# A change to a kernel

A Trainium2 kernel in raw Bass. Each change is traced through the code before it is run; then its result is given, and at the end why.

## The inputs

From the reference program:

~~~python
D_MODEL = 1024
BATCH = 1
SEQ = 512
DEPTH = 2
CHUNK = 64
Q_BLOCK = 128
EPS = 1e-6
NEG_INF = -1e30
MLA_HEADS = 8
QK_NOPE = 64
QK_ROPE = 32
V_HEAD = 64
Q_LORA = 256
KV_LORA = 128
ROPE_THETA = 10000.0
MLA_WIDTH = MLA_HEADS * V_HEAD
POOL_WINDOWS = (2, 4, 8, 16)
POOL_GROUPS = 4
POOL_GROUP_DIM = 64
POOL_WIDTH = POOL_GROUPS * POOL_GROUP_DIM
POOL_MAX_WIN = 16
SGU_BLOCK = 128
SGU_GROUPS = 4
SGU_GROUP_DIM = 64
SGU_WIDTH = SGU_GROUPS * SGU_GROUP_DIM
CONV_K = 3
CONV_WIDTH = 256
N_BRANCH = 4
D_FF = ((8 * D_MODEL + 3 * 256 - 1) // (3 * 256)) * 256
IN_SIZES = (Q_LORA, KV_LORA, QK_ROPE, POOL_WIDTH, SGU_WIDTH, SGU_WIDTH,
            CONV_WIDTH, CONV_WIDTH, CONV_WIDTH, N_BRANCH * D_MODEL)
IN_WIDTH = sum(IN_SIZES)
DEPTH_2 = 1
GRID_W = 64
CTX_LEN = 256
NA_HEADS = 8
NA_HEAD_DIM = 64
NA_WIN_ROWS = 8
NA_WIN_COLS = 16
GLA_HEADS = 4
GLA_DK = 64
GLA_DV = 128
GLA_GATE_RANK = 16
GLA_GATE_TAU = 16.0
GLA_LOG_ALPHA_MIN = -1.0
GLA_CHUNK = 64
N_MOD = 6
def setup_inputs(seed=0):
    out = dict(first_inputs(seed))
    for name, value in second_inputs(seed + 1).items():
        if name != "x":
            out[name + "_2"] = value
    return out
def setup_inputs(seed=0):
    import zlib
    import numpy as np
    out = dict(_drawn_inputs(seed))
    spreads = {}
    factors = {'g_cq': 7.263,
     'g_ckv': 4.575,
     'ctx_2': 5.787,
     'c_ctx_2': 3.493,
     'b_mod_2': 6.276,
     'norm1_g_2': 8.0,
     'norm2_g_2': 8.0,
     'na_q_norm_g_2': 8.0,
     'na_k_norm_g_2': 8.0,
     'na_rpb_2': 8.0,
     'gla_w_alpha_2': 6.223,
     'gla_b_alpha_2': 4.224,
     'gla_norm_g_2': 8.0,
     'w_branch_na_2': 2.981}
    for name, (base, spread) in spreads.items():
        noise = np.random.default_rng([zlib.crc32(name.encode()), seed]).standard_normal(out[name].shape)
        drawn = base * np.exp(spread * noise) if base else spread * noise
        out[name] = __import__('jax').numpy.asarray(drawn.astype(out[name].dtype))
    for name, factor in factors.items():
        out[name] = (out[name] * factor).astype(out[name].dtype)
    return out
~~~

## The kernel

This version passes the check below. Parts that the changes do not touch are left out, as marked.

~~~python
import numpy as np
import concourse.bass as bass
from concourse import mybir
from contextlib import ExitStack
F32 = mybir.dt.float32
F32R = mybir.dt.float32r
ALU = mybir.AluOpType
ACT = mybir.ActivationFunctionType
AXX = mybir.AxisListType.X
P, S, D, KT, TT = 128, 512, 1024, 8, 4
DEPTH, HEADS, FT, CTX = 2, 8, 22, 256
EPS = 1e-6
SCALE_MLA = (64 + 32) ** -0.5
BL = 140
B_CQ, B_KR, B_PIN, B_SU, B_SV, B_CVC, B_CVX, B_CVB = 0, (3, 5), (4, 6), 7, 9, 11, 13, 16
B_UQN, B_UQR, B_UKV, B_HEAD, B_BRA, B_OUT, B_FFN, B_DOWN = 15, 18, 19, 20, 52, 64, 72, 116
# ... lines 17 to 75 left out
class Count:
# ... lines 77 to 83 left out
    def enter(self, reg, per):
        self.outer.append((self.base, self.n, per))
        self.base, self.n = self.base + self.n + per * reg, 0
    def leave(self, rounds):
        base, n, per = self.outer.pop()
        assert self.n == per, (self.sem, self.n, per)
        self.base, self.n = base, n + per * rounds
def build(nc, io):
    NB = io["weights"].shape[0]
    ctx = ExitStack()
    with ctx:
        top = [((nc.sbuf_base + 63) // 64) * 64]
        def at(name, shape, offset, dt=F32):
# ... lines 97 to 105 left out
        act_hi, act_lo = keep("act_hi", [P, KT, S], F32R), keep("act_lo", [P, KT, S], F32R)
        w_raw = keep("w_raw", [P, 2, 1024])
        w_hi, w_lo = keep("w_hi", [P, 2, 1024], F32R), keep("w_lo", [P, 2, 1024], F32R)
        tmp = keep("tmp", [P, 4, S])
# ... lines 110 to 118 left out
        one = keep("one", [P, 8])
# ... lines 120 to 158 left out
        gate = late("gate", [P, 3, S])
# ... lines 160 to 166 left out
        rows, rows_pos = region(phase)
# ... lines 168 to 176 left out
        rstd_row, root_row = squares
# ... lines 178 to 227 left out
        bank = [ctx.enter_context(nc.psum_tensor(f"bank{i}", [P, 512], F32)) for i in range(8)]
# ... lines 229 to 233 left out
        hi_split, blocks_split, blocks_done = sem("hi_split"), sem("blocks_split"), sem("blocks_done")
        bank_free = [sem(f"bank_free{b}") for b in range(8)]
# ... lines 236 to 239 left out
        t_ready, hi_ready, lo_ready = sem("t_ready"), sem("hi_ready"), sem("lo_ready")
# ... lines 241 to 287 left out
        def _(sp):
            weights = io["weights"]
            mods = io["mods"]
            def load(b, j):
                sp.wait_ge(blocks_split, b + 1)
                sp.dma_start(w_raw[:, j, :], weights[b]).then_inc(raw_loaded[j], 16)
            for k in range(KT):
                sp.dma_start(resid[:, k, :], io["x"][k]).then_inc(x_loaded[k], 16)
            with sp.Fori(0, DEPTH) as l:
                with sp.Fori(0, B_DOWN // 2) as i:
                    for j in range(2):
                        load(BL * l + 2 * i + j, j)
                with sp.Fori(0, (BL - B_DOWN) // 4) as i:
# ... lines 301 to 309 left out
            with sp.Fori(B2 // 2, NB // 2) as i:
# ... lines 311 to 315 left out
        def _(pool):
            def split(b, j):
                nc.gpsimd.tensor_tensor(w_hi[:, j, :], w_raw[:, j, :], one[:, 0:1].to_broadcast([P, 1024]), ALU.mult)\
                    .then_inc(hi_split, 1)
                pool.wait_ge(hi_split, b + 1)
                nc.gpsimd.tensor_tensor(w_lo[:, j, :], w_raw[:, j, :], w_hi[:, j, :].bitcast(F32),
# ... lines 322 to 328 left out
            with pool.Fori(1, NB // 2) as i:
# ... lines 330 to 338 left out
        def _(pe):
            mm = nc.tensor.matmul
            def product(out, slot, tile, a_hi, a_lo, start, stop):
                w = slice(tile * P, tile * P + P)
                mm(out, w_hi[:, slot, w], a_hi, start=start, stop=False)
                mm(out, w_hi[:, slot, w], a_lo, start=False, stop=False)
                return mm(out, w_lo[:, slot, w], a_hi, start=False, stop=stop)
            def product_tok(out, slot, cols, a_hi, a_lo, start, stop):
                mm(out, a_hi, w_hi[:, slot, cols], start=start, stop=False)
                mm(out, a_lo, w_hi[:, slot, cols], start=False, stop=False)
                return mm(out, a_hi, w_lo[:, slot, cols], start=False, stop=stop)
            def take(b):
                pe.wait_ge(blocks_split, b + 3)
            def free(b, n):
                pe.wait_ge(bank_free[b], n + 1)
# ... lines 354 to 367 left out
            def x_norm_sum(n, k):
                pe.wait_ge(x_sq, 8 * n + k + 1)
                mm(bank[7][:, :], ones, squares[k % 2], start=(k == 0), stop=(k == KT - 1)).then_inc(x_summed, 1)
            def x_norm_sums(n, between=None):
                for k in range(KT):
                    x_norm_sum(n, k)
                    if between is not None:
                        between(k)
            def high_parts(out, slot, tile, rows_hi, rows_lo, start):
                mm(out, w_hi[:, slot, tile * P:tile * P + P], rows_hi, start=start, stop=False)
                mm(out, w_hi[:, slot, tile * P:tile * P + P], rows_lo, start=False, stop=False)
            def low_part(out, slot, tile, rows_hi, stop):
                return mm(out, w_lo[:, slot, tile * P:tile * P + P], rows_hi, start=False, stop=stop)
            def block_product(b, out, slot, rows_hi, rows_lo, ks, start=True, stop=True):
                pe.wait_ge(hi_split, b + 1)
                for t, k in enumerate(ks):
                    high_parts(out, slot, t, rows_hi[:, k, :], rows_lo[:, k, :], start and t == 0)
                take(b)
                for t, k in enumerate(ks):
                    last = low_part(out, slot, t, rows_hi[:, k, :], stop and k == ks[-1])
                last.then_inc(blocks_done, 1)
            def full(b, out, slot):
                block_product(b, out, slot, act_hi, act_lo, range(KT))
            def half_full(b, out, slot, half):
                if half == 0:
                    pe.wait_ge(hi_split, b + 1)
                    for k in range(KT):
                        mm(out, w_hi[:, slot, k * P:k * P + P], act_hi[:, k, :], start=(k == 0), stop=False)
                    for k in range(4):
                        mm(out, w_hi[:, slot, k * P:k * P + P], act_lo[:, k, :], start=False, stop=False)
                else:
                    for k in range(4, KT):
                        mm(out, w_hi[:, slot, k * P:k * P + P], act_lo[:, k, :], start=False, stop=False)
                    take(b)
                    for k in range(KT):
                        last = low_part(out, slot, k, act_hi[:, k, :], k == KT - 1)
                    last.then_inc(blocks_done, 1)
            def first_two(b, outs, lo0, slot, signal=True, norm=None):
                take(b)
                take(b + 1)
                lasts = [None, None]
                for k in range(KT):
                    pe.wait_ge(lo_ready, lo0 + k + 1)
                    for j in range(2):
                        lasts[j] = product(outs[j], (slot + j) % 2, k, act_hi[:, k, :], act_lo[:, k, :], k == 0,
                                           k == KT - 1)
                    if norm is not None:
                        x_norm_sum(norm, k)
# ... lines 416 to 432 stand in the diff
                        for part in range(3):
                            pe.wait_ge(f_lo_ready, f0 + 2 + (16 if part < 2 else FT))
                            block_product(b0 + 2 * FT + 12 * i + 3 * m + part, bank[m][:, :], (3 * m + part + odd) % 2,
                                          f_hi, f_lo, range(8 * part, min(8 * part + 8, FT)), part == 0, part == 2)
            def merging(l, b_bra, which, at, odd=0):
                at_hi, at_lo, _, _, _, _, heads_from = at
                with pe.Fori(0, 2) as i:
                    for pr in range(2):
                        b0 = b_bra + 6 * i + 3 * pr
                        for j in range(2):
                            free(j, which("bra", j, 2 * i + pr, l))
                            full(b_bra + 6 * i + 3 * pr + j, bank[j][:, :], (3 * pr + j + odd) % 2)
                        take(b0 + 2)
                        pe.wait_ge(bank_free[3], which(heads_from, 3, 3, l) + 2)
                        for j in range(2):
                            free(2 + j, which("bra", 2 + j, 2 * i + pr, l))
                            for k in range(4):
                                last = product(bank[2 + j][:, :], (3 * pr + odd) % 2, 4 * j + k, at_hi[:, k, :],
                                               at_lo[:, k, :], k == 0, k == 3)
                            last.then_inc(at_done if j == 0 else blocks_done, 1)
            def w_out(l, b_out, which, at, odd=0):
                _, _, _, _, m_hi, m_lo, _ = at
                for m in range(KT):
                    free(m % 4, which("out", m % 4, m // 4, l))
                    if m == 0:
                        take(b_out)
                        for k in range(KT):
                            pe.wait_ge(mrg_lo_ready, 8 * l + k + 1 + 2)
                            last = product(bank[0][:, :], odd, k, m_hi[:, k, :], m_lo[:, k, :], k == 0, k == KT - 1)
                        last.then_inc(blocks_done, 1)
                    else:
                        block_product(b_out + m, bank[m % 4][:, :], (m + odd) % 2, m_hi, m_lo, range(KT))
            pe.wait_ge(const_loaded, 16)
            x_norm_sums(0)
            with pe.Fori(0, DEPTH) as l:
                def early_bank(u):
                    free(EARLY_BANK[u], use("early", EARLY_BANK[u], EARLY_NTH[u], l))
                    return bank[EARLY_BANK[u]]
                first_two(BL * l + B_CQ, [early_bank(u)[:, :] for u in range(2)], 16 * l, B_CQ)
                full(BL * l + B_CQ + 2, early_bank(2)[:, :], (B_CQ + 2) % 2)
                kr_out = early_bank(3)
                def k_r(half):
                    b = B_KR[half]
                    take(BL * l + b)
                    for t in range(4):
                        last = product(kr_out[:, :], b % 2, t, act_hi[:, 4 * half + t, :],
                                       act_lo[:, 4 * half + t, :], half == 0 and t == 0, half == 1 and t == 3)
                    last.then_inc(blocks_done, 1)
                for u, b in ((4, B_PIN[0]), (5, B_PIN[1]), (6, B_SU), (7, B_SU + 1)):
                    if u < 6:
                        k_r(u - 4)
                    full(BL * l + b, early_bank(u)[:, :], b % 2)
# ... lines 485 to 495 left out
                for half in range(2):
                    take(BL * l + B_SV + half)
                    for tt in range(TT):
                        out = early_bank(8 + tt) if half == 0 else bank[tt]
                        for t in range(4):
                            k = 4 * half + t
                            tok = slice(tt * P, tt * P + P)
                            last = product_tok(out[:, 0:256], (B_SV + half) % 2, slice(t * 256, t * 256 + 256),
                                               act_hi[:, k, tok], act_lo[:, k, tok], k == 0, k == KT - 1)
# ... lines 505 to 510 left out
                for u in range(12, 16):
                    full(BL * l + B_CVC + u - 12, early_bank(u)[:, :], (B_CVC + u - 12) % 2)
                pe.wait_ge(cqn_lo, 3 * l + 3)
                take(BL * l + B_UQN)
                for m in range(4):
                    out = early_bank(16 + m)
                    for k in range(2):
                        last = product(out[:, :], B_UQN % 2, 2 * m + k, br_hi[:, k, :], br_lo[:, k, :], k == 0, k == 1)
                last.then_inc(blocks_done, 1)
                for u in range(20, 22):
                    full(BL * l + B_CVB + u - 20, early_bank(u)[:, :], (B_CVB + u - 20) % 2)
                def q_rope_tile(m):
                    out = early_bank(Q_ROPE_USE[m])
                    for k in range(2):
                        last = product(out[:, :], B_UQR % 2, 2 * m + k, br_hi[:, k, :], br_lo[:, k, :], k == 0, k == 1)
                    last.then_inc(q_rope_done if m < 3 else blocks_done, 1)
                def k_nope_tile(m):
                    product(early_bank(K_NOPE_USE[m])[:, :], B_UKV % 2, m, br_hi[:, 2, :], br_lo[:, 2, :], True, True)\
                        .then_inc(k_nope_done, 1)
                take(BL * l + B_UQR)
                for m in range(3):
                    q_rope_tile(m)
                take(BL * l + B_UKV)
# ... lines 534 to 537 left out
                for tt in range(TT):
                    tok = slice(tt * P, tt * P + P)
                    last = product_tok(early_bank(30 + tt)[:, :], B_UKV % 2, slice(512, 1024), br_hi[:, 2, tok],
# ... lines 541 to 556 left out
                with pe.Fori(0, HEADS // 2) as i:
                    for s in range(2):
                        h = 8 * l + 2 * i + s
                        b0 = BL * l + B_HEAD + 8 * i + 4 * s
                        def nth(b, k):
                            return use("head", b, (2 if b < 3 else 1) * (2 * i + s) + k, l)
                        free(0, nth(0, 0))
                        full(b0, bank[0][:, :], 0)
# ... lines 565 to 576 left out
                        for j in (1, 2):
                            free(j, nth(j, 0))
                            full(b0 + j, bank[j][:, :], j % 2)
# ... lines 580 to 587 left out
                        take(b0 + 3)
                        for j in range(3):
                            free(j, nth(j, 1))
                            for k in range(2):
                                last = product(bank[j][:, :], 1, 2 * j + k, br_hi[:, 2 * j + k, :],
                                               br_lo[:, 2 * j + k, :], k == 0, k == 1)
                            last.then_inc(branch_done if j < 2 else blocks_done, 1)
                    free(3, use("head", 3, i, l))
# ... lines 596 to 606 left out
                ffn(BL * l + B_FFN, 16 * l + 8, lambda b: use("ffn", b, 0, l), lambda b: use("down", b, 0, l), FT * l,
                    norm=2 * l + 1)
# ... lines 609 to 619 left out
            def take_bank(name):
                free(BANK_OF[name], USE_OF[name])
# ... lines 622 to 624 left out
            def context(name_c, slot, lo=False):
                out = take_bank(name_c)
                for k in range(KT):
                    if lo:
                        pe.wait_ge(ctx_lo, k + 1)
                    last = product(out[:, 0:CTX], slot, k, hc_hi[:, k, :], hc_lo[:, k, :], k == 0, k == KT - 1)
# ... lines 631 to 767 left out
            def in_tiles(p):
                pe.wait_ge(qk_ready, 2 * p + 2)
                for d in range(2):
                    c = 2 * d + p
                    decayed = (cum if d == 0 else la)
                    outs = [take_bank(f"att{2 * p + s}_{d}") for s in range(2)]
# ... lines 774 to 781 left out
            def outputs(p):
# ... lines 783 to 786 left out
                outs = [take_bank(f"o{2 * p + s}") for s in range(2)]
                for tt in range(TT):
# ... lines 789 to 792 left out
                    for n in (2 * tt, 2 * tt + 1):
                        for d in range(2):
                            decayed = (cum if d == 0 else la)
                            for s in range(2):
                                rows_s = slice(64 * s, 64 * s + 64)
                                last = mm(outs[s][:, n * 64:n * 64 + 64], states[rows_s, d, n, :],
# ... lines 799 to 832 left out
            def gla_spread(h):
                out = take_bank(f"ob{h}")
                for tt in range(TT):
                    rows = spread[:, 4 * h + tt, :] if h < 2 else o_spread_2[:, 4 * (h - 2) + tt, :]
                    last = mm(out[:, tt * P:tt * P + P], rows, ident, start=True, stop=True)
                part(last)
            def na_scores(n):
# ... lines 840 to 844 left out
                for s in range(2):
                    rows_s, out = slice(64 * s, 64 * s + 64), bank[4 + 2 * (n % 2) + s]
# ... lines 847 to 851 left out
                if b in (0, 3):
                    for s in range(2):
                        rows_s, out = slice(64 * s, 64 * s + 64), bank[4 + 2 * (n % 2) + s]
# ... lines 855 to 857 left out
                for s in range(2):
                    rows_s, out = slice(64 * s, 64 * s + 64), bank[4 + 2 * (n % 2) + s]
# ... lines 860 to 868 left out
            def na_values(n):
                p, b = divmod(n, 4)
                pe.wait_ge(na_prob_t_ready, 2 * n + 2)
                if b == 0:
                    free(3, use_2("na", 3, p, 0))
# ... lines 874 to 879 left out
            def na_gate(p, j, first, last):
                b = B2_NA + NA_GATE[p] + j
                slot, out = b % 2, bank[j][:, :]
                if first == 0:
                    free(j, use_2("na", j, NA_GATE_USE[p] if j == 0 else p, 0))
                    pe.wait_ge(hi_split, b + 1)
                for r in range(first, last):
                    part_, k = divmod(r, KT)
                    w = slice(k * P, k * P + P)
                    if part_ < 2:
                        mm(out, w_hi[:, slot, w], (act_hi if part_ == 0 else act_lo)[:, k, :], start=(r == 0),
                           stop=False)
                    else:
                        if r == 2 * KT:
                            take(b)
                        ins = low_part(out, slot, k, act_hi[:, k, :], k == KT - 1)
                        if k == KT - 1:
                            ins.then_inc(blocks_done, 1)
            def na_branch(p, j, ks):
                b = B2_NA + NA_BRANCH[p]
                to = 0 if j else 2
                if ks[0] == 0:
                    take(b)
                    pe.wait_ge(y_lo_ready, 4)
                    free(to, use_2("na", to, NA_BRANCH_USE[p] if j else p, 0))
                for k in ks:
                    ins = product(bank[to][:, :], b % 2, 4 * j + k, y_hi[:, k, :], y_lo[:, k, :], k == 0, k == 3)
                if ks[-1] == 3:
# ... lines 908 to 966 left out
            ffn(B2_FFN, 16 * DEPTH + 8, lambda b: use_2("ffn", b, 0, 0), lambda b: use_2("down", b, 0, 0), FT * DEPTH,
                B2_FFN % 2)
        @block.scalar
        def _(act):
# ... lines 971 to 973 left out
            def rows_out(n, b0, per):
                run(root[:, 4:5], ones[:, 0:1], ACT.Sqrt)
                for t in range(KT):
                    m = t % 4
                    act.wait_ge(blocks_done, b0 + per * (t + 1))
                    act.wait_ge(y_sum, 8 * n + t + 1)
                    run(squares[m % 2], bank[m][:, :], ACT.Square).then_inc(y_sq, 1)
                    if t == KT - 1:
                        act.wait_ge(y_sum, 8 * n + 8 + 2)
                        run(root[:, 0:4], bank[7][:, 0:4], ACT.Sqrt, bias=eps, scale=1.0 / D).then_inc(root_done, 1)
                    run(y[:, t, :], bank[m][:, :], ACT.Copy).then_inc(bank_free[m], 1)
            def x_squares(n, updated):
                for k in range(KT):
                    updated(k)
                    act.wait_ge(x_summed, 8 * n + k + 1)
                    run(squares[k % 2], resid[:, k, :], ACT.Square).then_inc(x_sq, 1)
            def x_norm(n):
                act.wait_ge(x_summed, 8 * n + 8 + 2)
                run(root_row, bank[7][:, :], ACT.Sqrt, bias=eps, scale=1.0 / D).then_inc(x_root, 1)
            def apply_hi(l):
                for k in range(KT):
                    act.wait_ge(t_ready, 8 * l + k + 1)
                    run(act_hi[:, k, :], tmp[:, k % 4, :], ACT.Copy).then_inc(hi_ready, 1)
# ... lines 997 to 1003 stand in the diff
            def ffn_scaled(b0, ordinal, f0):
                with act.Fori(0, FT // 2) as i:
                    for j in range(2):
                        act.wait_ge(bank_free[2 * j], ordinal(2 * j) + i + 2)
                        run(tmp[:, j, :], tmp[:, j, :], ACT.Silu).then_inc(silu_done, 1)
                        act.wait_ge(f_ready, f0 + 2 * i + j + 1)
                        run(f_hi[:, 2 * i + j, :], tmp[:, 2 + j, :], ACT.Copy).then_inc(f_hi_ready, 1)
            def merging(l, b_bra, which, at):
                at_hi, _, gates, _, m_hi, _, _ = at
                with act.Fori(0, 2) as i:
                    for pr in range(2):
                        b0 = b_bra + 6 * i + 3 * pr
                        for j in range(2):
                            act.wait_ge(blocks_done, b0 + j + 1)
                            act.wait_ge(bank_free[2 + j], which("bra", 2 + j, 2 * i + pr, l) + 1)
                            run(gates[:, j, :], bank[j][:, :], ACT.Sigmoid).then_inc(bank_free[j], 1)
# ... lines 1020 to 1031 left out
            with act.Fori(0, DEPTH) as l:
# ... lines 1033 to 1087 left out
                with act.Fori(0, HEADS // 2) as i:
                    for s in range(2):
                        h = 8 * l + 2 * i + s
                        b0 = BL * l + B_HEAD + 8 * i + 4 * s
                        def sigmoid(j):
                            act.wait_ge(blocks_done, b0 + j + 1)
                            run(gate[:, j, :], bank[j][:, :], ACT.Sigmoid).then_inc(bank_free[j], 1)
# ... lines 1095 to 1116 left out
                for k in range(KT):
                    act.wait_ge(x_ready, 16 * l + 8 + k + 1)
                    run(act_hi[:, k, :], resid[:, k, :], ACT.Copy, scale=col(G_PRE_FFN, k)).then_inc(hi_ready, 1)
# ... lines 1120 to 1122 left out
                ffn_scaled(BL * l + B_FFN, lambda b: use("ffn", b, 0, l), FT * l)
# ... lines 1124 to 1127 left out
            def out_of(name, dst, func=ACT.Copy, cols=S, part=slice(0, P), at_col=0, **kw):
# ... lines 1129 to 1133 left out
            def apply_hi_mod(n, shift):
                for k in range(KT):
                    act.wait_ge(t_ready, 8 * (DEPTH + n) + k + 1)
                    run(act_hi[:, k, :], tmp[:, k % 4, :], ACT.Identity, bias=mod(shift, k)).then_inc(hi_ready, 1)
# ... lines 1138 to 1142 left out
            out_of("lr", z_lr[0:32, 0:S], part=slice(0, 32))
            out_of("lr_c", z_lr[0:32, S:S + CTX], cols=CTX, part=slice(0, 32))
# ... lines 1145 to 1296 left out
            ffn(B2_FFN, lambda b: use_2("ffn", b, 0, 0), FT * DEPTH)
# ... lines 1298 to 1302 left out
        def _(dve):
            step = Count(dve_step)
            mod_there = [0, 0]
            v = nc.vector
            def did(ins):
                step.inc(ins)
                dve.wait_ge(step.sem, step.value())
            def y_squares(n, each=None):
                for t in range(KT):
                    if each is not None:
# ... lines 1313 to 1318 left out
                    else:
                        dve.wait_ge(y_sum, 8 * n + t + 2)
                        v.tensor_tensor(sum_sq, sum_sq, squares[t % 2], ALU.add).then_inc(y_sum, 1)
# ... lines 1322 to 1328 left out
            def x_norm_later(n):
                dve.wait_ge(x_root, n + 1)
                step.inc(v.reciprocal(rstd_row, root_row))
                return step.value()
            def x_norm(n):
                dve.wait_ge(step.sem, x_norm_later(n))
            def apply(a):
                def low(k):
                    dve.wait_ge(hi_ready, 8 * a + k + 1)
                    v.tensor_tensor(act_lo[:, k, :], tmp[:, k % 4, :], act_hi[:, k, :].bitcast(F32), ALU.subtract)\
                        .then_inc(lo_ready, 1)
                for k in range(KT):
                    if k >= 4:
                        dve.wait_ge(lo_ready, 8 * a + k - 3)
                    v.scalar_tensor_tensor(tmp[:, k % 4, :], resid[:, k, :], g_pre[:, k:k + 1], rstd_row,
                                           ALU.mult, ALU.mult).then_inc(t_ready, 1)
                    if k >= 1:
                        low(k - 1)
                low(KT - 1)
            def add_rows(gains, x0, then=None):
                def scaled(k):
                    if k >= 4:
                        dve.wait_ge(x_ready, x0 + k - 3)
                    step.inc(v.scalar_tensor_tensor(tmp[:, k % 4, :], y[:, k, :], col(gains, k), bank[6][:, :],
                                                    ALU.mult, ALU.mult))
                    return step.value()
                there = scaled(0)
                for k in range(KT):
                    following = scaled(k + 1) if k < KT - 1 else None
                    dve.wait_ge(step.sem, there)
                    v.tensor_tensor(resid[:, k, :], resid[:, k, :], tmp[:, k % 4, :], ALU.add).then_inc(x_ready, 1)
                    there = following
                    if then is not None and k >= 1:
                        then(k - 1)
                if then is not None:
                    then(KT - 1)
# ... lines 1365 to 1376 stand in the diff
                        dve.wait_ge(silu_done, f0 + 2 * i + j + 1)
                        v.tensor_tensor(tmp[:, 2 + j, :], tmp[:, 2 + j, :], tmp[:, j, :], ALU.mult).then_inc(f_ready, 1)
                        dve.wait_ge(f_hi_ready, f0 + 2 * i + j + 1)
                        v.tensor_tensor(f_lo[:, 2 * i + j, :], tmp[:, 2 + j, :], f_hi[:, 2 * i + j, :].bitcast(F32),
                                        ALU.subtract).then_inc(f_lo_ready, 1)
            def ffn(b0, ordinal, f0):
                with dve.Fori(0, FT // 2) as i:
                    for j in range(2):
                        dve.wait_ge(blocks_done, b0 + 4 * i + 2 * j + 2)
                        dve.wait_ge(bank_free[2 * j], ordinal(2 * j) + i + 2)
                        dve.wait_ge(f_lo_ready, f0 + 2 * i + j + 1)
                        v.tensor_tensor(tmp[:, 2 + j, :], tmp[:, j, :], bank[2 * j + 1][:, :], ALU.mult)\
                            .then_inc(bank_free[2 * j + 1], 1)
                        dve.wait_ge(f_hi_ready, f0 + 2 * i + j + 1)
                        v.tensor_tensor(f_lo[:, 2 * i + j, :], tmp[:, 2 + j, :], f_hi[:, 2 * i + j, :].bitcast(F32),
                                        ALU.subtract).then_inc(f_lo_ready, 1)
            def merging(l, b_bra, which, at):
                at_hi, at_lo, gates, sums, m_hi, m_lo, _ = at
                with dve.Fori(0, 2) as i:
                    step.enter(i, 4)
                    for pr in range(2):
                        b0 = b_bra + 6 * i + 3 * pr
                        for j in range(2):
                            m = 4 * i + 2 * pr + j
# ... lines 1401 to 1403 left out
                            else:
                                dve.wait_ge(blocks_done, b0 + 3)
# ... lines 1406 to 1408 left out
                            v.tensor_tensor(out, sums[:, m, :], out, ALU.add).then_inc(mrg_ready, 1)
# ... lines 1410 to 1416 left out
                    step.leave(2)
            def modulation(l, t):
                for u in range(3 * t, 3 * t + 3):
                    n, j, chunk = 24 * l + u, u % 4, u // 4
                    half, g = chunk // 3, chunk % 3
                    dve.wait_ge(mod_loaded[j], 96 * l + 16 * (u // 4) + 16)
                    for k in (2 * j, 2 * j + 1):
                        raw = mod_raw[:, j, k % 2 * 512:k % 2 * 512 + 512]
                        for who in ((1, 0) if g == 0 else (0,)):
                            sums, to = bank[4 + who][:, :], (8 * g if who == 0 else 24) + 4 * half
                            if k > 0:
                                dve.wait_ge(step.sem, mod_there[who])
                            if k == 7:
                                sums = mod_acc[:, to:to + 4, :].rearrange("p j c -> p (j c)")
                            if k == 0:
                                ins = v.tensor_scalar(sums, raw, cs[:, who, k:k + 1], None, ALU.mult)
                            else:
                                ins = v.scalar_tensor_tensor(sums, raw, cs[:, who, k:k + 1], bank[4 + who][:, :],
                                                             ALU.mult, ALU.add)
                            step.inc(ins)
                            mod_there[who] = step.value()
                    dve.wait_ge(step.sem, mod_there[0])
# ... lines 1439 to 1458 left out
            with dve.Fori(0, DEPTH) as l:
                step.enter(l, PER_LAYER)
# ... lines 1461 to 1474 left out
                for s in range(2):
                    last = v.tensor_tensor(k_st[64:96, s, :], rope_scr[0:32, 0, :], rope_scr[0:32, 1, :], ALU.add)
# ... lines 1477 to 1488 left out
                did(v.tensor_tensor(s2[:, :, 1:], pin[:, :, 1:], pin[:, :, :-1], ALU.add))
                did(v.tensor_tensor(s4[:, :, 3:], s2[:, :, 3:], s2[:, :, 1:-2], ALU.add))
                did(v.tensor_tensor(s2[:, 1, 7:], s4[:, 1, 7:], s4[:, 1, 3:-4], ALU.add))
                did(v.tensor_tensor(s4[:, 1, 15:], s2[:, 1, 15:], s2[:, 1, 7:-8], ALU.add))
                for half, win in ((slice(0, 64), s2), (slice(64, 128), s4)):
                    for c in range(2):
                        did(v.scalar_tensor_tensor(pooled[half, c, :], win[half, c, 16:],
                                                   const[half, C_WIN + c:C_WIN + c + 1], pin[half, c, 16:],
                                                   ALU.mult, ALU.subtract))
                    did(v.tensor_tensor(win[half, :, 16:32], win[half, :, 16:32], inv16[half], ALU.mult))
                    last = v.tensor_tensor(pooled[half, :, 0:16], win[half, :, 16:32], pin[half, :, 16:32],
                                           ALU.subtract)
                    if half.start == 0:
# ... lines 1502 to 1521 left out
                for c in range(2):
                    evacuated(14 + c)
                    did(v.tensor_scalar(bank[6 + c][:, :], cv_z[:, c, 0:S], col(CONV_W, c), None, ALU.mult))
                    for j in (1, 2):
                        did(v.scalar_tensor_tensor(bank[6 + c][:, :], cv_z[:, c, j:j + S], col(CONV_W, 2 * j + c),
                                                   bank[6 + c][:, :], ALU.mult, ALU.add))
# ... lines 1528 to 1532 left out
                for m in range(4):
# ... lines 1534 to 1541 left out
                    v.tensor_tensor(q_rope[:, m, :], out[0:64, :], rope_scr[:, 1, :], ALU.add)\
                        .then_inc(bank_free[EARLY_BANK[u]], 1)
                    evacuated(u)
                def stage_qk(i, heads=(0, 1)):
                    for s in heads:
                        half = slice(64 * s, 64 * s + 64)
                        v.tensor_copy(q_st[64:96, s, :], q_rope[32 * s:32 * s + 32, i, :])
                        v.tensor_copy(q_st[0:64, s, :], q_nope[half, i, :])
                        v.tensor_copy(k_st[0:64, s, :], k_nope[half, i, :]).then_inc(staged, 1)
# ... lines 1551 to 1567 left out
                for c in range(2):
                    dve.wait_ge(small_done, 4 * l + 3 + c)
                    out = bank[EARLY_BANK[36 + c]][:, :]
                    did(v.scalar_tensor_tensor(out.rearrange("p (b i) -> p b i", b=TT),
                                               out.rearrange("p (b i) -> p b i", b=TT), col(G_SGU, c),
                                               b_sgu[:, c:c + 1, :].to_broadcast([P, TT, P]), ALU.mult, ALU.add))
# ... lines 1574 to 1584 left out
                def head_pair(i, more):
                    for s in range(2):
                        h = 8 * l + 2 * i + s
                        b0 = BL * l + B_HEAD + 8 * i + 4 * s
# ... lines 1589 to 1604 left out
                        for j in range(3):
                            if j < 2:
                                dve.wait_ge(branch_done, 2 * h + j + 1)
                            else:
                                dve.wait_ge(blocks_done, b0 + 4)
# ... lines 1610 to 1642 left out
                def rows_low(k):
                    dve.wait_ge(hi_ready, 8 * (2 * l + 1) + k + 1)
                    v.scalar_tensor_tensor(act_lo[:, k, :], resid[:, k, :], col(G_PRE_FFN, k),
                                           act_hi[:, k, :].bitcast(F32), ALU.mult, ALU.subtract).then_inc(lo_ready, 1)
# ... lines 1647 to 1649 left out
                dve.wait_ge(f_lo_ready, FT * l + FT + 2)
# ... lines 1651 to 1669 left out
            def apply_mod(a, gain, shift):
                def low(k):
                    dve.wait_ge(hi_ready, 8 * a + k + 1)
                    v.scalar_tensor_tensor(act_lo[:, k, :], tmp[:, k % 4, :], mod(shift, k),
                                           act_hi[:, k, :].bitcast(F32), ALU.add, ALU.subtract).then_inc(lo_ready, 1)
                for k in range(KT):
                    if k >= 4:
                        dve.wait_ge(lo_ready, 8 * a + k - 3)
# ... lines 1678 to 1688 left out
            for k in range(KT):
                dve.wait_ge(ctx_hi, k + 1)
                v.scalar_tensor_tensor(hc_lo[:, k, :], ctx_n[:, k, :], mod(M_SHIFT1C, k),
                                       hc_hi[:, k, :].bitcast(F32), ALU.add, ALU.subtract).then_inc(ctx_lo, 1)
            def rope_2(name, name_s, dst, signal):
# ... lines 1694 to 1699 left out
                for m in range(2):
                    read_out(dve, f"{name_s}{m}")
                    v.tensor_tensor(dst[:, m, :], dst[:, m, :], tmp[:, 2 + m, :], ALU.add).then_inc(signal, 1)
            dve.wait_ge(lo_ready, 8 * (2 * DEPTH + 1))
            rope_2("kg", "ks", k_g, k_rope_2)
# ... lines 1705 to 1716 left out
            for c in range(4):
                v.tensor_tensor_scan(cum[:, c, 0:S], starts, la[:, c, 0:S], 0.0, ALU.mult, ALU.add)
                last = v.tensor_tensor_scan(cum[:, c, S:], ones_row, la[:, c, S:], 0.0, ALU.mult, ALU.add)
# ... lines 1720 to 1722 left out
            for c in (0, 2, 1, 3):
                chunks = slice(0, S)
                total = totals[:, c, :].unsqueeze(2).to_broadcast([P, 8, 64])
                if c < 2:
                    v.tensor_tensor(la[:, c, chunks].rearrange("p (n t) -> p n t", n=8), total,
                                    cum[:, c, chunks].rearrange("p (n t) -> p n t", n=8), ALU.subtract)
                    v.tensor_scalar(la[:, c, S:], cum[:, c, S:], -1.0, cum[:, c, 767:768], ALU.mult, ALU.add)\
# ... lines 1730 to 1738 left out
            for r in range(3):
                v.tensor_copy(spread[:, :, :].rearrange("p j (s c) -> p (j s) c", s=2),
                              rroot_k[:, 16 * r:16 * r + 16].unsqueeze(2).to_broadcast([P, 16, 64])).then_inc(k_spread, 1)
                for j in range(2):
                    cols = slice(1024 * r + 512 * j, 1024 * r + 512 * j + 512)
# ... lines 1744 to 1761 left out
            for p in range(2):
                if p == 1:
                    ready(dve, "o1")
                for d in range(2):
# ... lines 1766 to 1771 left out
                    for n in order:
                        half = n % 2
                        name = f"u{half}_{c}"
                        ready(dve, name)
                        to = n + 1 if d == 0 else n - 1
                        ins = v.scalar_tensor_tensor(
                            states[:, d, to, :], states[:, d, n, :], decay[:, c, n:n + 1],
                            bank[BANK_OF[name]][:, n // 2 * P:n // 2 * P + P], ALU.mult, ALU.add)
# ... lines 1780 to 1786 left out
                for s in range(2):
# ... lines 1788 to 1798 left out
                    v.tensor_tensor(tmp[:, 2 + s, :], tmp[:, 2 + s, :], other.rearrange("p t i -> p (t i)"), ALU.add)\
# ... lines 1800 to 1819 left out
            def gla_roots(r):
                to = o_spread_2 if r else spread[:, :, :]
                v.tensor_copy(to, rroot_o[:, 8 * r:8 * r + 8].unsqueeze(2).to_broadcast([P, 8, P]))\
# ... lines 1823 to 1831 left out
            def na_rows(n):
                p, b = divmod(n, 4)
                for s in range(2):
                    j, scores = 2 * (n % 2) + s, bank[4 + 2 * (n % 2) + s]
                    slot = 2 * (p % 2) + s
                    scale, unscale = (t[:, 2 * p + s, b:b + 1] for t in (q_scale, q_unscale))
                    dve.wait_ge(na_scored, 2 * n + s + 1)
                    if b == 0:
                        dve.wait_ge(bias_loaded[slot], 16 * (p // 2) + 16)
                    did(v.scalar_tensor_tensor(scores[:, 0:256], bias[:, slot, b, :], unscale, scores[:, 0:256],
                                               ALU.mult, ALU.add))
# ... lines 1843 to 1882 left out
                    na_low(p - 1)
                if b == 3 and p > 0:
                    na_gated(p - 1, 1, True)
            na_gated(3, 1, False)
            na_gated(3, 0, True)
            na_low(3)
            merging(DEPTH, B2_BRA, use_2, merge_2)
            def add_gated(b0, per, group, stage):
                for m in range(KT):
                    dve.wait_ge(blocks_done, b0 + per * (m + 1))
                    v.scalar_tensor_tensor(resid[:, m, :], bank[m % 4][:, :], mod(group, m), resid[:, m, :],
                                           ALU.mult, ALU.add).then_inc(bank_free[m % 4], 1)
                for b in range(4):
                    dve.wait_ge(bank_free[b], use_2(stage, b, 0, 0) + 3)
            add_gated(B2_OUT, 1, M_GATE1, "out")
            x_norm(2 * DEPTH + 1)
            apply_mod(2 * DEPTH + 1, gain2, M_SHIFT2)
            ffn(B2_FFN, lambda b: use_2("ffn", b, 0, 0), FT * DEPTH)
            add_gated(B2_FFN + 2 * FT, 3, M_GATE2, "down")
PER_LAYER = 191
def m_blocks(w):
    k, m = w.shape
    return w.reshape(k // P, P, m // P, P).transpose(2, 1, 0, 3).reshape(m // P, P, k)
def k_blocks(w):
    k, c = w.shape
    n = 1024 // c
    return w.reshape(k // P // n, n, P, c).transpose(0, 2, 1, 3).reshape(-1, P, 1024)
def tiles(ts):
    ts = list(ts) + [np.zeros((P, P), np.float32)] * (-len(ts) % 8)
    return np.stack(ts).reshape(-1, 8, P, P).transpose(0, 2, 1, 3).reshape(-1, P, 1024)
# ... lines 1913 to 1919 stand in the diff
    cq, ckv, kr, pin, su, sv, cvb, cvc, cvx, gates = np.split(a["w_in"][l], np.cumsum(sizes)[:-1], axis=1)
    z = np.zeros((D, 32), np.float32)
    krs = np.concatenate([kr, z, kr[:, 16:], kr[:, :16], z], 1)
    uq = a["w_uq"][l].reshape(256, HEADS, 96)
    r = uq[:, :, 64:]
    sw = np.concatenate([r[:, :, 16:], r[:, :, :16]], 2)
    uqn = uq[:, :, :64].reshape(256, 512)
    uqr = np.concatenate([r.reshape(256, 4, 64), sw.reshape(256, 4, 64)], 2).reshape(256, 512)
    ukv = a["w_ukv"][l].reshape(128, HEADS, 128)
    ukv = np.concatenate([ukv[:, :, :64].reshape(128, 512), ukv[:, :, 64:].reshape(128, 512)], 1)
    krt = [krs[k * P:k * P + P] for k in range(KT)]
    out = [m_blocks(cq), m_blocks(ckv), tiles(krt[:4]), m_blocks(pin)[:1], tiles(krt[4:]),
           m_blocks(pin)[1:], m_blocks(su), k_blocks(sv),
           m_blocks(cvc), m_blocks(cvx)]
    uqn, uqr = (tiles([tile_of(w, k, m) for m in range(4) for k in range(2)]) for w in (uqn, uqr))
    out += [uqn, m_blocks(cvb), uqr]
    out.append(ukv[None])
    ga, gb, gc, gd = (m_blocks(g) for g in np.split(gates, 4, axis=1))
    for m in range(KT):
        out += [gb[m:m + 1], gc[m:m + 1], gd[m:m + 1]]
        out.append(tiles([tile_of(a[n][l], k, m) for n in ("w_br_b", "w_br_c", "w_br_d") for k in range(2)]))
    for m in range(0, KT, 2):
        out += [ga[m:m + 2], tiles([tile_of(a["w_br_a"][l], k, m + j) for j in range(2) for k in range(4)])]
    out.append(m_blocks(a["w_out"][l]))
    out += ffn_blocks(a["w_ffn_gate"][l], a["w_ffn_up"][l], a["w_ffn_down"][l])
    return out
def second_blocks(a):
# ... lines 1947 to 1950 left out
    out = [m_blocks(lr), m_blocks(k_g), k_blocks(v_g), m_blocks(k_na), m_blocks(v_na),
           m_blocks(q_g), m_blocks(og)[:1], m_blocks(q_na), m_blocks(og)[1:]]
    assert sum(len(o) for o in out) == N_EARLY
    ga, gb = m_blocks(m_a), m_blocks(m_b)
# ... lines 1955 to 1959 left out
    out.append(m_blocks(a["w_out_2"][0]))
# ... lines 1961 to 1963 left out
def mod_blocks(w):
    tiles_ = w.reshape(KT, P, 48, P)[:, :, mod_order()].reshape(KT, P, 2, 3, 2, 512)
    return tiles_.reshape(4, 2, P, 2, 3, 2, 512).transpose(3, 5, 4, 0, 2, 1, 6).reshape(48, P, 1024)
def second_params(a):
# ... lines 1968 to 1970 left out
    for half, pos in ((0, t // 64), (1, t % 64)):
        ang = (pos.astype(np.float32)[:, None] * freqs).T
        cos, sin = np.cos(ang), np.sin(ang)
        for r in (32 * half, 64 + 32 * half):
# ... lines 1975 to 1977 left out
    same = j // 64 == i // 64
# ... lines 1979 to 1988 left out
    c[:, S_BA:S_BA + 4] = columns(a["gla_b_alpha_2"][0].reshape(-1))
# ... lines 1990 to 1992 left out
def bias_rows(rpb):
    grid = np.arange(S).reshape(8, 8, 8).transpose(1, 0, 2).reshape(8, 64)
    tiles_ = np.concatenate([grid[0], grid[7], grid[1:7].reshape(-1)]).reshape(4, P)
    q = grid.reshape(4, P)[:, :, None]
    k = np.stack([np.concatenate([tiles_[t] for t in ts[:2]]) for ts in NA_TILES])[:, None, :]
# ... lines 1998 to 2002 left out
    return padded[:, k // 64 - q // 64 + 7, cols].transpose(0, 2, 1, 3).reshape(HEADS, P, 1024)
def columns(g):
    return g.reshape(-1, P).T
def layer_params(a, l):
# ... lines 2007 to 2010 left out
    bs = np.repeat(a["sgu_b"][l].reshape(2, 2, 1, P).transpose(1, 2, 0, 3), 64, axis=1).reshape(P, 256)
    return np.concatenate(
        [columns(a["g_pre_mix"][l]), columns(a["g_cq"][l]), columns(a["g_ckv"][l]), columns(a["pool_scale"][l]),
         columns(a["g_sgu_v"][l]), columns(a["conv_w"][l].reshape(-1)), columns(a["g_post_mix"][l]),
         columns(a["g_pre_ffn"][l]), columns(a["g_post_ffn"][l]), wp.reshape(P, 256),
         a["sgu_w"][l].transpose(2, 0, 1).reshape(P, 512), bs], axis=1)
def constants():
# ... lines 2018 to 2025 left out
    for g, w in enumerate((2, 4, 8, 16)):
        rows = slice(64 * (g % 2), 64 * (g % 2) + 64)
        c[rows, C_INV + 16 * (g // 2):C_INV + 16 * (g // 2) + 16] = 1.0 / np.minimum(t + 1, w)
        c[rows, C_WIN + g // 2] = 1.0 / w
# ... lines 2030 to 2033 left out
def kernel(**inputs):
# ... lines 2035 to 2037 left out
    arrays = {
        "x": a["x"][0].T.reshape(KT, P, S),
        "weights": np.concatenate([b for l in range(DEPTH) for b in layer_blocks(a, l)] + second_blocks(a)),
        "params": np.stack([layer_params(a, l) for l in range(DEPTH)]),
        "const": constants(),
        "ctx": a["ctx_2"][0].T.reshape(KT, P, CTX).transpose(1, 0, 2),
        "cs": np.stack([columns(a["c_2"][0]), columns(a["c_ctx_2"])], 1),
        "mods": mod_blocks(a["w_mod_2"][0]),
        "g_pre": np.stack([columns(g) for g in a["g_pre_mix"]] + [np.zeros((P, KT), np.float32)]),
        "second": second_params(a),
        "bias": bias_rows(a["na_rpb_2"][0]),
        "swap": np.eye(P, dtype=np.float32)[np.arange(P).reshape(4, 2, 16)[:, ::-1].reshape(-1)],
    }
    arrays = {k: np.ascontiguousarray(v) for k, v in arrays.items()}
    assert arrays["weights"].shape[0] == B2 + N_EARLY + 100
    nc = bacc.Bacc("TRN2", target_bir_lowering=False, num_devices=1)
    io = {k: nc.dram_tensor(k, v.shape, F32, kind="ExternalInput").ap() for k, v in arrays.items()}
    io["out"] = nc.dram_tensor("out", (KT, P, S), F32, kind="ExternalOutput").ap()
    build(nc, io)
    r = run_bass_kernel_spmd(nc, [arrays], core_ids=[0])
    return np.ascontiguousarray(r.results[0]["out"].reshape(D, S).T)[None]
~~~

## The check

Each version is built for the chip and then run in the instruction-level simulator with its race detector on. The run must end, and the outputs must be finite and agree with the reference within bounds. A version can fail by a data race, a semaphore race, a deadlock, NaN or inf, wrong values, a read of memory that it has not written, or a refusal by the build. The simulator fills memory that was never written with NaN and refuses most reads of bytes that still belong to an earlier tile.

## Change 1, to the kernel above

~~~diff
--- before.py
+++ after.py
@@ -416,17 +416,48 @@
                 if signal:
                     for last in lasts:
                         last.then_inc(blocks_done, 1)
+            def row_halves(outs, weights, slot, k, rows, start, stop):
+                for half in range(2):
+                    for j in range(2):
+                        p = slice(64 * (half ^ j), 64 * (half ^ j) + 64)
+                        at_w = (4 * j + k % 4) * P
+                        last = mm(outs[j], weights[p, slot, at_w:at_w + P], rows[p, k, :], start=start and half == 0,
+                                  stop=stop and half == 1)
+                return last
+            def two_tiles(b, outs, slot, half):
+                ks = range(4 * half, 4 * half + 4)
+                pe.wait_ge(hi_split, b + 1)
+                for k in ks:
+                    row_halves(outs, w_hi, slot, k, act_hi, k == 0, False)
+                    row_halves(outs, w_hi, slot, k, act_lo, False, False)
+                take(b)
+                for k in ks:
+                    last = row_halves(outs, w_lo, slot, k, act_hi, False, k == KT - 1)
+                last.then_inc(blocks_done, 1)
             def ffn(b0, lo0, ordinal, down_ordinal, f0, odd=0, norm=None):
-                def pairs(i, js):
-                    for j in js:
-                        free(j, ordinal(j) + i)
-                        full(b0 + 4 * i + j, bank[j][:, :], (j + odd) % 2)
+                def pair(i, q):
+                    for j in range(2):
+                        free(2 * q + j, ordinal(2 * q + j) + i)
+                    for half in range(2):
+                        two_tiles(b0 + 4 * i + 2 * q + half, [bank[2 * q][:, :], bank[2 * q + 1][:, :]],
+                                  (half + odd) % 2, half)
                 for j in range(2):
                     free(j, ordinal(j))
-                first_two(b0, [bank[0][:, :], bank[1][:, :]], lo0, odd, norm=norm)
-                pairs(0, (2, 3))
+                take(b0)
+                take(b0 + 1)
+                for k in range(KT):
+                    pe.wait_ge(lo_ready, lo0 + k + 1)
+                    for j in range(2):
+                        last = product(bank[j][:, :], (k // 4 + odd) % 2, 4 * j + k % 4, act_hi[:, k, :],
+                                       act_lo[:, k, :], k == 0, k == KT - 1)
+                    if k % 4 == 3:
+                        last.then_inc(blocks_done, 1)
+                    if norm is not None:
+                        x_norm_sum(norm, k)
+                pair(0, 1)
                 with pe.Fori(1, FT // 2) as i:
-                    pairs(i, range(4))
+                    pair(i, 0)
+                    pair(i, 1)
                 with pe.Fori(0, 2) as i:
                     for m in range(4):
                         free(m, down_ordinal(m) + i)
@@ -997,7 +1028,7 @@
             def ffn(b0, ordinal, f0):
                 with act.Fori(0, FT // 2) as i:
                     for j in range(2):
-                        act.wait_ge(blocks_done, b0 + 4 * i + 2 * j + 1)
+                        act.wait_ge(blocks_done, b0 + 4 * i + 2 * j + 2)
                         run(tmp[:, j, :], bank[2 * j][:, :], ACT.Silu).then_inc(bank_free[2 * j], 1)
                         act.wait_ge(bank_free[2 * j + 1], ordinal(2 * j + 1) + i + 2)
                         run(f_hi[:, 2 * i + j, :], tmp[:, 2 + j, :], ACT.Copy).then_inc(f_hi_ready, 1)
@@ -1365,12 +1396,11 @@
             def ffn_scaled(rstd_there, b0, ordinal, f0):
                 with dve.Fori(0, FT // 2) as i:
                     for j in range(2):
-                        dve.wait_ge(blocks_done, b0 + 4 * i + 2 * j + 1)
+                        dve.wait_ge(blocks_done, b0 + 4 * i + 2 * j + 2)
                         dve.wait_ge(f_lo_ready, f0 + 2 * i + j + 1)
                         dve.wait_ge(step.sem, rstd_there)
                         v.tensor_tensor(tmp[:, j, :], bank[2 * j][:, :], rstd_row, ALU.mult)\
                             .then_inc(bank_free[2 * j], 1)
-                        dve.wait_ge(blocks_done, b0 + 4 * i + 2 * j + 2)
                         v.tensor_tensor(tmp[:, 2 + j, :], bank[2 * j + 1][:, :], rstd_row, ALU.mult)\
                             .then_inc(bank_free[2 * j + 1], 1)
                         dve.wait_ge(bank_free[2 * j + 1], ordinal(2 * j + 1) + i + 2)
@@ -1913,7 +1943,8 @@
 def tile_of(w, k, m):
     return w[k * P:k * P + P, m * P:m * P + P]
 def ffn_blocks(gate, up, down):
-    gu = np.stack([m_blocks(gate), m_blocks(up)], 1).reshape(-1, P, 1024)
+    gu = np.stack([m_blocks(gate), m_blocks(up)], 1).reshape(FT, 2, P, 2, 512)
+    gu = gu.transpose(0, 3, 2, 1, 4).reshape(-1, P, 1024)
     return [gu] + [tiles([tile_of(down, k, m) for k in range(FT)]) for m in range(KT)]
 def layer_blocks(a, l):
     sizes = (256, 128, 32, 256, 256, 256, 256, 256, 256, 4096)
~~~

### Trace

1. The diff, hunk by hunk.
 - PE helpers: `row_halves` issues four 64-row matmuls per k into `outs[0]` and `outs[1]`. `two_tiles` consumes one weight block for two banks.
 - PE `ffn`: `pairs` becomes `pair(i, q)` on banks 2q and 2q+1. `first_two` is replaced by an inline loop over `lo_ready`, with `blocks_done` raised at k = 3 and k = 7.
 - ACT `ffn`: the wait on `blocks_done` moves from +1 to +2.
 - DVE `ffn_scaled`: the first wait moves from +1 to +2, and the second wait is removed.
 - Host `ffn_blocks`: the gate/up blocks are reordered by k half.

2. Host layout. `m_blocks(gate)` is (22, 128, 1024), with column k*128 + c inside a block. D_FF is 11*256 = 2816 = 22*128, so FT = 22 fits. The stack is (22, 2, 128, 1024), viewed as (22, 2, P, 2, 512), that is m, gate/up, partition, k half, k%4 and c. `transpose(0, 3, 2, 1, 4)` gives m, half, partition, gate/up, 512. Block 2m+half therefore holds gate or up tile j for k at column 512*j + 128*(k%4). The kernel reads `at_w = (4 * j + k % 4) * P`. For j = 1, k = 6 that is 6*128 = 768, and the host has 512 + 2*128 = 768. The two agree. The count stays at 44 blocks, so `2 * FT` in the down part holds. The call that builds the second program's ffn blocks is in left-out lines, so nothing is concluded from it.

3. Block and slot numbers. `pair(i, q)` uses `b0 + 4*i + 2*q + half`. With m = 2i+q this is 2m+half, matching step 2. Trip i = 0, q = 1 takes blocks 2 and 3; i = 5 takes 20 to 23; i = 10 takes 40 to 43, the last of the 44. The slot is `(half + odd) % 2`, and b0 + 4i + 2q has b0's parity. For the layers BL = 140 and B_FFN = 72 are even and odd is 0; for the second call odd is `B2_FFN % 2`. The slot matches the parity of b.

4. The inline first pair. `take(b0)` and `take(b0 + 1)` precede all reads, so both w_hi and w_lo of the two slots are there. Product k reads slot `(k // 4 + odd) % 2`, column tile 4j + k%4. At k = 3 the increment sits on the j = 1 product, the last reader of block b0. Could the refill of that slot overtake an earlier read? TensorE matmuls complete in program order, as the Trainium skill states in its TensorE page, so that increment covers all reads of block b0. At k = 7 the second increment covers block b0+1. `x_norm_sum` still runs after each k, on bank 7, with its old `x_sq` wait.

5. Accumulation flags. The first pair has start at k = 0 on each bank and stop at k = 7. In `two_tiles` half 0, the call with k = 0 passes start True, and `start and half == 0` puts it on the first matmul of outs[0] and the first of outs[1]. Everything after is False, including the whole second block, where k starts at 4. Does a K = 64 first matmul cover the bank? The output is all 128 partitions by 512 columns, so the bits are cleared and set over the whole bank; the row count limits only the contraction. Stop comes on the half = 1 matmuls at k = 7 in the w_lo pass, once per bank.

6. Arithmetic of `row_halves`. For j = 0 the partitions are 0-63 then 64-127; for j = 1 they are 64-127 then 0-63. Each bank receives both halves of the 128 contraction rows once. The terms are w_hi*act_hi, w_hi*act_lo and w_lo*act_hi, the same three as `product`. Both operands use the same slice p, starting at 0 or 64, both allowed row tile positions. Other code already slices `states[rows_s, ...]` by 64 partitions for a matmul.

7. Is there a bank conflict between row tiles? The skill's PSUM page warns that different row tiles may not write one bank at the same time. The order is A: rows 0-63 to bank 2q; B: rows 64-127 to bank 2q+1; C: rows 64-127 to bank 2q; D: rows 0-63 to bank 2q+1. A and B may overlap on different banks. C writes A's bank from the other row tile, but C shares B's row tile, so it streams after B, and B starts after A. D follows C in start order, so it too comes after B, the other writer of its bank. Next k: A' shares rows with D, and D starts no earlier than C, the other writer of A' bank; B' starts after A', so after D. Every same-bank pair from different row tiles is separated by a matmul sharing a row tile. The margin is the few nanoseconds of issue skew, and no semaphore stands there; data order rests on in-order completion.

8. Weight readiness. `two_tiles` waits `hi_split >= b + 1` before w_hi and `take(b)` before w_lo, as `block_product` does. The final matmul carries the `blocks_done` increment. For half 0, that matmul is the last reader of the slot; block b+1 sits in the other slot. `act_lo` was awaited fully by the `lo_ready` loop before any `pair`.

9. Consumers. Gate bank 2j is now complete only at the second block, b0 + 4i + 2j + 1, whose count is b0 + 4i + 2j + 2. ACT `ffn` now waits +2. DVE `ffn_scaled` waits +2 before reading bank 2j, and the later read of bank 2j+1 is covered by the same wait, so the removed wait takes nothing away. DVE `ffn` already waits +2.

10. Does asking for both banks first make a cycle? `pair(i, q)` waits for banks 2q and 2q+1 of the previous trip. Their release needs blocks up to b0 + 4(i-1) + 2q + 1, all issued before. In the first trip, `pair(0, 1)` asks for banks 2 and 3, whose earlier users wait on no ffn block. The ACT and DVE waits at +2 need only the pair already issued. Totals of `blocks_done` stay at 44 per ffn: 2 + 2 + 10*4.

11. Forecast. Layout, slots, flags, counts and consumer waits agree. The riskiest new access is a bank accumulated from two row tiles; the order `64 * (half ^ j)` together with in-order matmuls closes it, though a stricter bank-conflict rule would catch it as a race. The version is expected to pass.

Verdict before the run: it passes the check (chance of passing: 73 in 100).

### Result

The version failed with a data race.

~~~text
PsumBankConflict: PSUM bank conflict (core 0): PE WRITE(bank2) and the earlier PE WRITE(bank2) both use PSUM bank 2, partitions 0-31, and nothing orders them: the earlier instruction is PE instruction #1961 and engine PE is only synchronized with PE instructions through #1946. PSUM collision: two Tensor Engine matmuls from different row tiles (stationary operands at SBUF partitions 0 and 64, tiling mode 64x128) write the same PSUM bank quadrant (partitions 0-127 and 0-127) without ordering. The PE array runs different row tiles of one tiling mode concurrently; on trn2 this is NRT error 1004 (PSUM_COLLISION) at 4 or more fp32 columns per matmul and silently wrong sums at 1-2 columns.
Prior Instruction I-2101 :  PE Matmult wait:S[hi_split]>=R[PE_tmp_1986] out=[dt.float32@bank2_set:[[512, 128], [1, 512]]] in=[dt.float32r@act_hi_50_set:[[4096, 64], [1, 512]], dt.float32r@w_hi_53_set:[[2048, 64], [1, 128]]] start_tensor_calc=True stop_tensor_calc=False tile_size=(64, 128) tile_position=(0, 0) 
Current Instruction I-2103 :  PE Matmult out=[dt.float32@bank2_set:[[512, 128], [1, 512]]] in=[dt.float32r@act_hi_50_set+262144:[[4096, 64], [1, 512]], dt.float32r@w_hi_53_set+131072:[[2048, 64], [1, 128]]] start_tensor_calc=False stop_tensor_calc=False tile_size=(64, 128) tile_position=(64, 0) 
~~~

## Trying a fix

The message names two writes of bank 2: I-2101, the earlier one, from partition 0 with `start_tensor_calc=True`, and I-2103 from partition 64. They are the j = 0 matmuls of `half` 0 and 1 in the first `row_halves` of `pair(0, 1)`. Between them stands only the other tile's matmul into bank 3, and PE is synchronized with itself only through #1946, short of #1961. Step 7 treats shared-row streaming as order between row tiles; it is not. The setting line is `for half in range(2):` inside `row_halves`, which turns each bank's rows at every k. A repair needs a completion wait at every turn. Grouping all products of one orientation, and starting the second block in the first block's last orientation, leaves one turn per block and keeps the paired row tiles.

~~~diff
--- before.py
+++ after.py
@@ -239,4 +239,5 @@
         x_sq, x_summed, x_root = sem("x_sq"), sem("x_summed"), sem("x_root")
         t_ready, hi_ready, lo_ready = sem("t_ready"), sem("hi_ready"), sem("lo_ready")
+        rows_turned = sem("rows_turned")
         cq_ss, cq_root, cq_spread, cq_bc, cqn_t, cqn_hi, cqn_lo = (sem(n) for n in (
             "cq_ss", "cq_root", "cq_spread", "cq_bc", "cqn_t", "cqn_hi", "cqn_lo"))
@@ -417,23 +418,27 @@
                     for last in lasts:
                         last.then_inc(blocks_done, 1)
-            def row_halves(outs, weights, slot, k, rows, start, stop):
-                for half in range(2):
-                    for j in range(2):
-                        p = slice(64 * (half ^ j), 64 * (half ^ j) + 64)
-                        at_w = (4 * j + k % 4) * P
-                        last = mm(outs[j], weights[p, slot, at_w:at_w + P], rows[p, k, :], start=start and half == 0,
-                                  stop=stop and half == 1)
+            def row_halves(outs, weights, slot, k, rows, turn, start, stop):
+                for j in range(2):
+                    p = slice(64 * (turn ^ j), 64 * (turn ^ j) + 64)
+                    at_w = (4 * j + k % 4) * P
+                    last = mm(outs[j], weights[p, slot, at_w:at_w + P], rows[p, k, :], start=start, stop=stop)
                 return last
-            def two_tiles(b, outs, slot, half):
+            def two_tiles(b, outs, slot, half, turned):
                 ks = range(4 * half, 4 * half + 4)
                 pe.wait_ge(hi_split, b + 1)
                 for k in ks:
-                    row_halves(outs, w_hi, slot, k, act_hi, k == 0, False)
-                    row_halves(outs, w_hi, slot, k, act_lo, False, False)
+                    row_halves(outs, w_hi, slot, k, act_hi, half, k == 0, False)
+                    row_halves(outs, w_hi, slot, k, act_lo, half, False, False)
                 take(b)
                 for k in ks:
-                    last = row_halves(outs, w_lo, slot, k, act_hi, False, k == KT - 1)
+                    last = row_halves(outs, w_lo, slot, k, act_hi, half, False, False)
+                last.then_inc(rows_turned, 1)
+                pe.wait_ge(rows_turned, turned)
+                for k in ks:
+                    row_halves(outs, w_hi, slot, k, act_hi, 1 - half, False, False)
+                    row_halves(outs, w_hi, slot, k, act_lo, 1 - half, False, False)
+                    last = row_halves(outs, w_lo, slot, k, act_hi, 1 - half, False, k == KT - 1)
                 last.then_inc(blocks_done, 1)
-            def ffn(b0, lo0, ordinal, down_ordinal, f0, odd=0, norm=None):
+            def ffn(b0, lo0, ordinal, down_ordinal, f0, odd=0, norm=None, turns=0):
                 def pair(i, q):
                     for j in range(2):
@@ -441,5 +446,5 @@
                     for half in range(2):
                         two_tiles(b0 + 4 * i + 2 * q + half, [bank[2 * q][:, :], bank[2 * q + 1][:, :]],
-                                  (half + odd) % 2, half)
+                                  (half + odd) % 2, half, turns + 4 * i + 2 * q + half - 1)
                 for j in range(2):
                     free(j, ordinal(j))
@@ -637,5 +642,5 @@
                 y_norm_spread(2 * l)
                 ffn(BL * l + B_FFN, 16 * l + 8, lambda b: use("ffn", b, 0, l), lambda b: use("down", b, 0, l), FT * l,
-                    norm=2 * l + 1)
+                    norm=2 * l + 1, turns=(2 * FT - 2) * l)
                 def mod_sums(j0, n):
                     for j in range(j0, j0 + n):
@@ -997,5 +1002,5 @@
             x_norm_sums(2 * DEPTH + 1)
             ffn(B2_FFN, 16 * DEPTH + 8, lambda b: use_2("ffn", b, 0, 0), lambda b: use_2("down", b, 0, 0), FT * DEPTH,
-                B2_FFN % 2)
+                B2_FFN % 2, turns=(2 * FT - 2) * DEPTH)
         @block.scalar
         def _(act):
~~~

Within an orientation each bank has one row tile; `rows_turned` orders the change, and the second block begins as the first ended. The next pair reaches its banks through `bank_free`. Each ffn turns 42 times, so `turns` is 42 per earlier call, and the first wait asks for 1 more. Start stays on each bank's first matmul, stop on its last. One semaphore is new; left-out `second_blocks` calling `ffn_blocks` is likely, and a hidden fault remains possible. Chance of passing: 83 in 100.

The patched version passed the check.

The pass confirms that one completion wait per turn orders the row tiles; the patched version was not run on a chip. The patch cures the fault and keeps the paired tiles. It gives up overlap across each turn, and half of the `w_hi` matmuls now follow `take(b)`. The sentence "A repair needs a completion wait at every turn" is too strict: a repair that gives each row tile its own bank needs no such wait. That `second_blocks` calls `ffn_blocks` was a guess.

## Why change 1 failed

The rule is in the message and on the Trainium skill's PSUM page: software must order different row tiles of one tiling mode that write one bank quadrant. Before the change, `full` used 128-row operands, so one row tile wrote each bank. A chip would be harmed if the two overlap: the page measured error 1004 at 4 or more fp32 columns, and these write 512. Whether the interposed matmul always prevents overlap there is not run.

The trace in hindsight. Step 7 met the exact pair (A, then C) and let it go with "C shares B's row tile, so it streams after B, and B starts after A". Starting after A does not mean that A has finished. The step itself conceded that "no semaphore stands there" and rested on "in-order completion", which orders results and does not forbid two tiles writing a bank in the same cycle. The warning that it cited was enough. Between two row tiles of one tiling mode that write one bank quadrant, in-order completion becomes an order through a wait on it, as `rows_turned` gives in the patched version. Step 11 named the access as riskiest and still called it closed.

The `states[rows_s, ...]` slices of step 6 show only that 64-row operands are already in use; there `outs[s]` gives each row half its own output within the loop shown, so they do not bear on a shared bank. Step 10's total of `blocks_done` is right for the gate and up blocks: 2 + 2 + 10*4 = 44; the down part adds 24 of its own, 3 for each of 8 tiles. Steps 2, 3, 5 and 9 hold for the printed lines.

To carry over. When a change splits a contraction into partition halves, list which PSUM bank each row tile writes: two row tiles of one tiling mode into one bank quadrant need a real ordering, such as a wait on the earlier matmul's completion, or separate banks; another matmul of that mode issued between them, or in-order completion that nothing waits on, does not count as one.
